# A change to a kernel

A Trainium2 kernel in Tile. Each change is traced through the code before it is run; then its result is given, and at the end why.

## The inputs

From the reference program:

~~~python
D_MODEL = 1024
BATCH = 1
SEQ = 2048
DEPTH = 1
D_MIX = D_MODEL
CONV_CH = D_MIX // 2
CONV_GROUPS = 8
CONV_WIDTH = 31
SB_HEADS = 8
SB_HEAD_DIM = 64
SB_WIDTH = SB_HEADS * SB_HEAD_DIM
Q_BLOCK = 128
D_FF = int(math.ceil((8 * D_MODEL / 3) / 256) * 256)
IN_COLS = 2 * CONV_CH + 3 * SB_WIDTH
EPS = 1e-6
kernel_name = "hymba_conformer_stickbreaking_sandwich"
_drawn_inputs = setup_inputs
def setup_inputs(seed: int = 0) -> dict:
    key = jax.random.key(seed)
    ks = jax.random.split(key, 16)
    nrm = jax.random.normal
    def gain(k, shape):
        return 1.0 + 0.05 * nrm(k, shape, jnp.float32)
    return {
        "x": nrm(ks[0], (BATCH, SEQ, D_MODEL), jnp.float32),
        "g_pre_mix": gain(ks[1], (DEPTH, D_MODEL)),
        "w_in": nrm(ks[2], (DEPTH, D_MODEL, IN_COLS), jnp.float32) * D_MODEL ** -0.5,
        "conv_w": nrm(ks[3], (DEPTH, CONV_WIDTH, 1, CONV_CH), jnp.float32) * CONV_WIDTH ** -0.5,
        "conv_b": 0.02 * nrm(ks[4], (DEPTH, CONV_CH), jnp.float32),
        "conv_ln_g": gain(ks[5], (DEPTH, CONV_CH)),
        "conv_ln_b": 0.02 * nrm(ks[6], (DEPTH, CONV_CH), jnp.float32),
        "attn_norm_g": gain(ks[7], (DEPTH, SB_HEADS, SB_HEAD_DIM)),
        "w_out": nrm(ks[8], (DEPTH, D_MIX, D_MODEL), jnp.float32) * D_MIX ** -0.5,
        "g_post_mix": gain(ks[9], (DEPTH, D_MODEL)),
        "g_pre_ffn": gain(ks[10], (DEPTH, D_MODEL)),
        "w_gate": nrm(ks[11], (DEPTH, D_MODEL, D_FF), jnp.float32) * D_MODEL ** -0.5,
        "w_up": nrm(ks[12], (DEPTH, D_MODEL, D_FF), jnp.float32) * D_MODEL ** -0.5,
        "w_down": nrm(ks[13], (DEPTH, D_FF, D_MODEL), jnp.float32) * D_FF ** -0.5,
        "g_post_ffn": gain(ks[14], (DEPTH, D_MODEL)),
    }
def setup_inputs(seed=0):
    import zlib
    import numpy as np
    out = dict(_drawn_inputs(seed))
    spreads = {}
    factors = {'conv_b': 3.474, 'conv_ln_b': 6.38}
    for name, (base, spread) in spreads.items():
        noise = np.random.default_rng([zlib.crc32(name.encode()), seed]).standard_normal(out[name].shape)
        drawn = base * np.exp(spread * noise) if base else spread * noise
        out[name] = __import__('jax').numpy.asarray(drawn.astype(out[name].dtype))
    for name, factor in factors.items():
        out[name] = (out[name] * factor).astype(out[name].dtype)
    return out
~~~

## The kernel

This version passes the check below. Parts that the changes do not touch are left out, as marked.

~~~python
from contextlib import ExitStack
from itertools import cycle
import concourse.bass as bass
import concourse.tile as tile
from concourse import mybir
from concourse.masks import make_identity
from concourse._compat import with_exitstack
F32 = mybir.dt.float32
F32R = mybir.dt.float32r
BF16 = mybir.dt.bfloat16
AF = mybir.ActivationFunctionType
ALU = mybir.AluOpType
AX = mybir.AxisListType
PSUM = bass.MemoryType.PSUM
DRAM = bass.MemoryType.DRAM
P = 128
S = 2048
D = 1024
KT = D // P
CH = 512
CB = CH // P
NH = 8
DH = 64
FF = 2816
NF = FF // P
G = 512
NG = S // G
TT = G // P
CW = 31
PAD = CW - 1
EPS = 1e-6
NEG = -1e30
NOM = 4
NA = 6
PLAN = (
    ("prep", 0, 6, ("scaled", 0, 0, 0)),
    ("gv", 0, 44),
    ("qkv", 0, 66, ("stats", 1, 1, 1), ("turned", 1, 8, 1)),
    ("prep", 1, 6),
    ("qkv", 1, 66),
    ("gv", 1, 44, ("stats", 2, 0, 1)),
    ("mix", 0, 0),
    ("out", 0, 48, ("turned", 2, 3, 1)),
    ("prep", 2, 6),
    ("qkv", 2, 66, ("residual", 0, 1, 3)),
    ("gv", 2, 44, ("stats", 3, 0, 1)),
    ("mix", 1, 0),
    ("out", 1, 48, ("turned", 3, 3, 1)),
    ("prep", 3, 6),
    ("qkv", 3, 66, ("residual", 1, 1, 3)),
    ("gv", 3, 44),
    ("mix", 2, 0),
    ("out", 2, 48, ("hscaled", 0, 4, 0)),
    ("fprep", 0, 6),
    ("c11", 0, 120, ("residual", 2, 1, 1), ("hscaled", 1, 5, 0), ("tprep", 0, 6, 2), ("hscaled", 2, 19, 0)),
    ("fprep", 2, 6),
    ("c11", 2, 120),
)
ATTN = ((80, 0.0), (832, 1.0))
TAPS = ((50, 0.0), (205, 0.168), (230, 0.25), (385, 0.418), (394, 0.5), (545, 0.668), (558, 0.75), (832, 1.0))
SUMS = ((130, 0.0), (820, 1.0))
def at(line, pos):
    for (x0, y0), (x1, y1) in zip(line, line[1:]):
        if pos < x1:
            return y0 + (y1 - y0) * max(pos - x0, 0) / (x1 - x0)
    return line[-1][1]
LAG = 4
FOLD = 3
BACK = 5
class Side:
    def __init__(self, gen, scale=1.0):
        self.gen = gen
        self.scale = scale
        self.pos = 0.0
        self.wait = None
        self.over = False
    def step(self):
        if self.over or (self.wait is not None and not self.wait()):
            return False
        self.wait = None
        try:
            r = next(self.gen)
        except StopIteration:
            self.over = True
            return False
        if callable(r):
            self.wait = r
        else:
            self.pos += r * self.scale
        return True
    def reach(self, pos):
        while self.pos < pos and self.step():
            pass
def beside(main, total, sides):
    starts = [sd.pos for sd, _ in sides]
    now = 0.0
    for r in main:
        if callable(r):
            while not r():
                if not any([sd.step() for sd, _ in sides]):
                    raise RuntimeError("nothing can go on")
            continue
        now += r / total
        for (sd, end), p0 in zip(sides, starts):
            sd.reach(p0 + (end - p0) * min(now, 1.0))
        yield r
@with_exitstack
def layer_kernel(ctx: ExitStack, tc: tile.TileContext, x, xT, g_pre_mix, w_in, conv_w, conv_b, ln_g, ln_b,
                 attn_g, w_out, g_post_mix, g_pre_ffn, w_gate, w_up, w_down, g_post_ffn, out):
    nc = tc.nc
    cp = ctx.enter_context(tc.tile_pool(name="consts", bufs=1))
    dp = ctx.enter_context(tc.tile_pool(name="scratch", bufs=1, space=DRAM))
    wp = ctx.enter_context(tc.tile_pool(name="weights", bufs=2))
    rp = ctx.enter_context(tc.tile_pool(name="rows", bufs=3))
    sp = ctx.enter_context(tc.tile_pool(name="small", bufs=2))
    mm = ctx.enter_context(tc.tile_pool(name="mm", bufs=2, space=PSUM))
    idr = cp.tile([P, P], F32R, name="idr")
    id32 = idr.bitcast(F32)
    nhalf = cp.tile([P, 8], F32, name="nhalf")
    nc.gpsimd.memset(nhalf, -0.5)
    rstd1 = cp.tile([P, S // P], F32, name="rstd1")
    rstd2 = cp.tile([P, S // P], F32, name="rstd2")
    hd = [dp.tile([P, D], F32, name=f"hd{t}") for t in range(S // P)]
    waiting = []
    def const(pool, name, src, shape):
        t = pool.tile(shape, F32, name=name)
        waiting.append((t, src))
        return t
    def load_consts(n):
        for t, src in waiting[:n]:
            nc.sync.dma_start(t, src)
        del waiting[:n]
    gpm = const(cp, "gpm", g_pre_mix, [P, KT])
    def bank(name):
        return mm.tile([P, G], F32, tag="mm", name=name)
    def ev(name, dt=F32, n=G):
        return rp.tile([P, n], dt, tag="ev", name=name, bufs=4)
    def row(name):
        return rp.tile([P, D], F32, tag="row", name=name, bufs=4)
    def gain(src):
        t = rp.tile([P, D], F32, tag="gain", name="gain", bufs=1)
        nc.sync.dma_start(t, src.partition_broadcast(P))
        return t
    def rstd_of(dst, ss, n, tag="ms"):
        w = dst.shape[-1]
        m = sp.tile([P, 8], F32, tag=tag, name=tag, bufs=4)
        nc.gpsimd.tensor_scalar(m[:, 0:w], ss, 1.0 / n, EPS, ALU.mult, ALU.add)
        nc.gpsimd.tensor_tensor(dst, m[:, 0:w], nhalf[:, 0:w], ALU.pow)
    def rms_of(dst, src):
        ss = sp.tile([P, 1], F32, tag="ss", name="ss", bufs=4)
        nc.scalar.activation(ev("junk", BF16, D), src, AF.Square, accum_out=ss)
        rstd_of(dst, ss, D)
    kept = {}
    def load_w(w, dst=None):
        src, n = w
        H = wp.tile([P, D], F32R, tag="wH", name="wH", bufs=3) if dst is None else dst[0]
        L = wp.tile([P, D], F32R, tag="wL", name="wL", bufs=3) if dst is None else dst[1]
        key = id(src), n
        if key in kept:
# ... lines 160 to 162 left out
        raw = wp.tile([P, D], F32, tag="raw", name="raw")
# ... lines 164 to 166 left out
        kept[key] = [dp.tile([P, D], F32, name=f"w{i}_{len(kept)}") for i in "HL"]
# ... lines 168 to 170 left out
    class Weights:
        def __init__(self, srcs, ahead=2):
            self.srcs = list(srcs)
            self.tiles = []
            self.n = 0
            self.ahead = ahead
        def next(self):
            while len(self.tiles) < min(self.n + 1 + self.ahead, len(self.srcs)):
                self.tiles.append(load_w(self.srcs[len(self.tiles)]))
            self.n += 1
            return self.tiles[self.n - 1]
    def split(ps, H, L):
        nc.scalar.activation(H, ps, AF.Copy)
        nc.vector.tensor_tensor(L, ps, H.bitcast(F32), ALU.subtract)
    def dense(pss, WH, WL, aH, aL):
        for k in range(KT):
            kc = slice(k * P, (k + 1) * P)
            for t, ps in enumerate(pss):
                nc.tensor.matmul(ps, WL[:, kc], aH[t](k), start=k == 0, stop=False)
            for t, ps in enumerate(pss):
                nc.tensor.matmul(ps, WH[:, kc], aH[t](k), start=False, stop=False)
            for t, ps in enumerate(pss):
                nc.tensor.matmul(ps, WH[:, kc], aL[t](k), start=False, stop=k == KT - 1)
    def to_col(rows, k, Hs, Ls, g, banks=bank):
        ps = banks("tps")
        for t in range(TT):
            nc.tensor.transpose(ps[:, t * P:(t + 1) * P], rows[t][:, k * P:(k + 1) * P], id32)
        H = Hs[k // 4][:, k % 4, :]
        nc.scalar.activation(H, ps, AF.Copy, scale=g[:, k:k + 1])
        nc.vector.scalar_tensor_tensor(Ls[k // 4][:, k % 4, :], ps, g[:, k:k + 1], H.bitcast(F32), ALU.mult,
                                       ALU.subtract)
    A = ExitStack()
    M = ExitStack()
    cm = M.enter_context(tc.tile_pool(name="mixed", bufs=1, side="right"))
    cc = ctx.enter_context(tc.tile_pool(name="mixconsts", bufs=1))
    xp = ctx.enter_context(tc.tile_pool(name="acts", bufs=1))
    C = ExitStack()
    fup = C.enter_context(tc.tile_pool(name="sums", bufs=1))
    vp = C.enter_context(tc.tile_pool(name="conv", bufs=1))
    ap = A.enter_context(tc.tile_pool(name="attn", bufs=2))
    pp = A.enter_context(tc.tile_pool(name="psum", bufs=2, space=PSUM))
# ... lines 212 to 220 left out
    msk = cc.tile([P, P], F32, name="msk")
# ... lines 222 to 224 left out
    one = cc.tile([P, 1], F32, name="one")
    nc.gpsimd.memset(one, 1.0)
    gl = []
    for c in range(CB):
        t = vp.tile([P, PAD + G], F32, name=f"glu{c}")
# ... lines 230 to 234 left out
    for g in range(NG):
        for h in range(NH):
            qd[h, g] = dp.tile([2, DH, G], F32R, name=f"qd{h}_{g}")
            kd[h, g] = dp.tile([P, G], F32R, name=f"kd{h}_{g}")
        for p in range(CB):
            vd[p, g] = dp.tile([P, 2, G], F32R, name=f"vd{p}_{g}")
    done = set()
    def need(*what):
        return lambda: all(w in done for w in what)
    xs = {}
    rows = {}
    def scaled(T):
        r = row("xrow")
        nc.sync.dma_start(r, x[T * P:(T + 1) * P, :])
        rs = sp.tile([P, 1], F32, tag="rs", name="rs", bufs=4)
        rms_of(rs, r)
        nc.vector.tensor_scalar(r, r, rs, None, ALU.mult)
        rows[T] = r
    rbs = {}
    def stats(T):
        r = row("xrow")
        nc.sync.dma_start(r, x[T * P:(T + 1) * P, :])
        rms_of(rstd1[:, T:T + 1], r)
        done.add(("stats", T))
    def turned(T):
        g, kp = divmod(T, TT)
        if kp == 0:
# ... lines 262 to 266 left out
            rb = fup.tile([P, G], F32, tag="rb", name="rb")
# ... lines 268 to 273 left out
        rows["x", T] = r
    def hscaled(T):
        assert ("h", T) in done
        r = row("hrow")
        nc.sync.dma_start(r, hd[T])
        nc.vector.tensor_scalar(r, r, rstd2[:, T:T + 1], None, ALU.mult)
        rows["h", T] = r
    def cols(rs, tiles, g, banks=bank):
        for k in range(KT):
            to_col(rs, k, *tiles, g, banks)
            yield 1
    def prep(g):
        xs[g] = xtiles()
        if g == 0:
            idle = cycle(("z", "at"))
            yield from cols([rows[t] for t in range(TT)], xs[g], gpm,
                            lambda name: pp.tile([P, G], F32, tag=next(idle), name=name))
            return
        Hs, Ls = xs[g]
        for k in range(KT):
            r = rows["x", g * TT + k // 2][:, k % 2, :]
            H = Hs[k // 4][:, k % 4, :]
# ... lines 296 to 299 left out
    def xtiles():
        Hs, Ls = [], []
        for hf in range(2):
            H = xp.tile([P, 4, G], F32R, tag="xH", name="xH", bufs=2)
            L = xp.tile([P, 4, G], F32R, tag="xL", name="xL", bufs=2)
            Hs.append(H)
            Ls.append(L)
        return Hs, Ls
    base = {"val": 0, "gate": CB, "q": 2 * CB, "k": 3 * CB, "v": 4 * CB}
    def inproj(g, order):
        Hs, Ls = xs[g]
        aH = [lambda k: Hs[k // 4][:, k % 4, :]]
        aL = [lambda k: Ls[k // 4][:, k % 4, :]]
        wts = Weights([(w_in, base[kind] + c) for kind, c in order])
        sg = None
        later = None
        for kind, c in order:
            ps = bank("inps")
            dense([ps], *wts.next(), aH, aL)
            if later is not None:
                later()
                later = None
            if kind == "gate":
                sg = ev("sg")
                nc.scalar.activation(sg, ps, AF.Sigmoid)
            elif kind == "val":
                if g > 0:
                    yield need(("taps", g - 1, c))
                    nc.gpsimd.tensor_copy(gl[c][:, 0:PAD], gl[c][:, G:G + PAD])
                nc.vector.tensor_tensor(gl[c][:, PAD:PAD + G], ps, sg, ALU.mult)
            elif kind == "v":
                vs = ev("vs")
                nc.scalar.activation(vs, ps, AF.Copy)
                def later(c=c, vs=vs):
                    pt = bank("vps").rearrange("p (t h d) -> p t h d", t=TT, h=2)
                    for t in range(TT):
                        nc.tensor.transpose(pt[:, t, :, :].rearrange("p h d -> p (h d)"), vs[:, t * P:(t + 1) * P],
                                            id32)
                    for h in range(2):
                        vt = ev("vt", F32R)
                        v4 = vt.rearrange("p (t l d) -> p t l d", t=TT, l=2)
                        split(pt[:, :, h, :], v4[:, :, 0, :], v4[:, :, 1, :])
                        nc.sync.dma_start(vd[c, g][:, h, :].bitcast(F32), vt.bitcast(F32))
                    done.add(("v", g, c))
            else:
                H = ev("qkH", F32R)
                L = ev("qkL", F32R)
                split(ps, H, L)
                for h in range(2):
                    hp = slice(h * DH, (h + 1) * DH)
                    if kind == "q":
                        dsts = (qd[2 * c + h, g][0], qd[2 * c + h, g][1])
                    else:
                        dsts = (kd[2 * c + h, g][0:DH, :], kd[2 * c + h, g][DH:P, :])
                    nc.sync.dma_start(dsts[0].bitcast(F32), H[hp, :].bitcast(F32))
                    nc.sync.dma_start(dsts[1].bitcast(F32), L[hp, :].bitcast(F32))
            if kind != "v":
                done.add((kind, g, c))
            yield 1
        if later is not None:
            later()
    conv = {}
    def taps(g):
        if g > 0:
            yield need(("mix", g - 1))
        acc = vp.tile([P, CB, G], F32, tag="acc", name="acc", bufs=1)
        conv[g] = acc
        for c in range(CB):
            yield need(("val", g, c))
            a = pp.tile([P, G], F32, tag="cv", name="cv", bufs=1)
            tc.keep_in_program_order(
                nc.vector.tensor_scalar(a, gl[c][:, 0:G], cw[:, c, 0:1], cb_[:, c:c + 1], ALU.mult, ALU.add))
            yield 1
            for k in range(1, CW):
                to = acc[:, c, :] if k == CW - 1 else a
                tc.keep_in_program_order(
                    nc.vector.scalar_tensor_tensor(to, gl[c][:, k:k + G], cw[:, c, k:k + 1], a, ALU.mult, ALU.add))
                yield 1
            done.add(("taps", g, c))
        for _ in range(LAG):
            yield 3
        yield from convnorm(g)
    def convnorm(g):
        acc = conv[g]
        for t in range(TT):
            ts_ = slice(t * P, (t + 1) * P)
            ps = bank("lps")
            for c in range(CB):
                nc.tensor.transpose(ps[:, c * P:(c + 1) * P], acc[:, c, ts_], id32)
            y = vp.tile([P, CH], F32, tag="cy", name="cy", bufs=1)
            nc.scalar.activation(y, ps, AF.Copy)
            st = sp.tile([P, 6], F32, tag="st", name="st")
            nc.vector.bn_stats(st, y)
            mv = sp.tile([P, 3], F32, tag="mv", name="mv")
            nc.vector.bn_aggr(mv[:, 0:2], st)
            rstd_of(mv[:, 2:3], mv[:, 1:2], 1, "msc")
            nc.vector.scalar_tensor_tensor(y, y, mv[:, 0:1], lng, ALU.subtract, ALU.mult)
            nc.vector.scalar_tensor_tensor(y, y, mv[:, 2:3], lnb, ALU.mult, ALU.add)
            s = vp.tile([P, CH], F32, tag="cs", name="cs", bufs=1)
            nc.scalar.activation(s, y, AF.Sigmoid)
            nc.gpsimd.tensor_tensor(s, y, s, ALU.mult)
            for _ in range(LAG):
                yield 3
            pt = bank("cps").rearrange("p (c t) -> p c t", c=CB)
            for c in range(CB):
                nc.tensor.transpose(pt[:, c, :], s[:, c * P:(c + 1) * P], id32)
            nc.scalar.activation(acc[:, :, ts_], pt, AF.Copy)
        done.add(("conv", g))
    mc = {}
    def mix(g, tiles=None):
        yield need(("conv", g), ("attn", g))
        Hs, Ls = xtiles() if tiles is None else tiles()
        mc[g] = (Hs, Ls)
        for k in range(KT):
            m = conv[g][:, k, :] if k < CB else ma[g, k - CB]
            H = Hs[k // CB][:, k % CB, :]
            nc.scalar.activation(H, m, AF.Copy)
            nc.vector.tensor_tensor(Ls[k // CB][:, k % CB, :], m, H.bitcast(F32), ALU.subtract)
        done.add(("mix", g))
        yield 1
    ma = {}
    def attn(g):
        heads = {}
        def begin(h):
            QH = ap.tile([P, G], F32R, tag="QH", name="QH")
            QL = ap.tile([P, G], F32R, tag="QL", name="QL")
            for i in range(2):
                hp = slice(i * DH, (i + 1) * DH)
                nc.sync.dma_start(QH[hp, :].bitcast(F32), qd[h, g][0].bitcast(F32))
                nc.sync.dma_start(QL[hp, :].bitcast(F32), qd[h, g][1].bitcast(F32))
            return dict(QH=QH, QL=QL, prev=[one] * TT, o=None)
        def fetch(h, c):
            K = ap.tile([P, G], F32R, tag="K", name="K")
            V = ap.tile([P, G], F32R, tag="V", name="V")
            nc.sync.dma_start(K.bitcast(F32), kd[h, c].bitcast(F32))
            nc.sync.dma_start(V.bitcast(F32), vd[h // 2, c][:, h % 2, :].bitcast(F32))
            return dict(h=h, c=c, K=K, V=V, A=[])
        def scores(u, j):
# ... lines 438 to 440 left out
            K = u["K"]
            z = pp.tile([P, G], F32, tag="z", name="z")
# ... lines 443 to 447 left out
            om = ap.tile([P, G + 1], F32, tag="om", name="om", bufs=NOM)
            nc.gpsimd.tensor_copy(om[:, G:G + 1], hd_["prev"][j])
            nc.scalar.activation(om[:, G - w:G], z[:, 0:w], AF.Sigmoid, scale=-0.125)
            a = ap.tile([P, G], F32, tag="A", name="A", bufs=NA)
# ... lines 452 to 455 left out
            pv = sp.tile([P, 1], F32, tag="pv", name="pv", bufs=8)
# ... lines 457 to 460 left out
        def values(u, b):
            hd_ = heads[u["h"]]
            diag = u["c"] == g
            if hd_["o"] is None:
                hd_["o"] = pp.tile([P, G], F32, tag="o", name="o", bufs=1)
            o = hd_["o"]
            q0 = b * P if diag else 0
            pt = pp.tile([P, G], F32, tag="at", name="at")
            for j in range(q0 // P, TT):
                nc.tensor.transpose(pt[:, j * P:(j + 1) * P], u["A"][j][:, b * P:(b + 1) * P], id32)
            TH = ap.tile([P, G], F32R, tag="TH", name="TH")
            TL = ap.tile([P, G], F32R, tag="TL", name="TL")
# ... lines 473 to 478 left out
        def fold_halves(h):
            p = h // 2
            if h % 2 == 0:
                ot = ap.tile([P, TT, 2, DH], F32, tag="ot", name="ot", bufs=1)
# ... lines 483 to 485 left out
            pf = pp.tile([P, TT, 2, DH], F32, tag="at", name="pf")
# ... lines 487 to 489 left out
            if h % 2 == 1:
                o3 = ot.rearrange("p t h d -> p (t h) d")
                sq = ap.tile([P, 2 * TT, DH], F32, tag="oT", name="sq", bufs=1)
                nc.scalar.activation(sq, o3, AF.Square)
                ss = sp.tile([P, 2, 8], F32, tag="ss8", name="ss8")
# ... lines 495 to 497 left out
        def back(h):
            p = h // 2
            ot = pair[p]
            pt = pp.tile([P, G], F32, tag="at", name="po")
            for j in range(TT):
                nc.tensor.transpose(pt[:, j * P:(j + 1) * P], ot[:, j, :, :].rearrange("p h d -> p (h d)"), id32)
            m = cm.tile([P, G], F32, tag=f"ma{p}", name="ma", bufs=2)
            nc.scalar.activation(m, pt, AF.Copy, scale=ag[:, p:p + 1])
            ma[g, p] = m
# ... lines 507 to 509 left out
        for n in range(len(units) + 1):
# ... lines 511 to 530 left out
            if last is not None and last["c"] == 0:
                h = last["h"]
                oT = ap.tile([P, G], F32, tag="oT", name="oT", bufs=1)
# ... lines 534 to 539 left out
        for _, fn, a in later:
# ... lines 541 to 545 left out
    def outproj(g, rows_, n=2):
        Hs, Ls = mc[g]
        wts = Weights([(w_out, n) for n in range(KT)])
        for e in range(2):
            es = slice(e * G, (e + 1) * G)
            for kp in range(0, CB, n):
                ws = [wts.next() for _ in range(n)]
                for t in range(TT):
                    us = slice(t * P, (t + 1) * P)
                    ps = bank("ops")
                    for i in range(2 * n):
                        k = 2 * kp + i
                        H, L = (h[k // CB][:, k % CB, us] for h in (Hs, Ls))
                        WH, WL = (m[:, i % 2 * G:(i % 2 + 1) * G] for m in ws[i // 2])
                        nc.tensor.matmul(ps, L, WH, start=i == 0, stop=False)
                        nc.tensor.matmul(ps, H, WH, start=False, stop=False)
                        nc.tensor.matmul(ps, H, WL, start=False, stop=i == 2 * n - 1)
                    if kp == 0:
                        nc.scalar.activation(rows_[t][:, es], ps, AF.Copy)
                    else:
                        nc.vector.tensor_tensor(rows_[t][:, es], ps, rows_[t][:, es], ALU.add)
                    if t % 2 or n == 1 and t == TT - 1:
                        yield 1 / (1 + (n == 1))
        ys[g] = rows_
        done.add(("out", g))
    def big():
        t = [cm.tile([P, 2, D], F32, tag="big", name="big", bufs=2) for _ in range(2)]
        return [t[i // 2][:, i % 2, :] for i in range(TT)]
    gpo = []
    def residual(T, keep=False):
        g, t = divmod(T, TT)
        if t == 0:
            gpo.append(gain(g_post_mix))
        y = ys[g][t]
        r = [ev("xr2") for _ in range(2)]
        for e in range(2):
            nc.sync.dma_start(r[e], x[T * P:(T + 1) * P, e * G:(e + 1) * G])
        rs = sp.tile([P, 1], F32, tag="rs", name="rs", bufs=4)
        rms_of(rs, y)
        nc.vector.scalar_tensor_tensor(y, y, rs, gpo[-1], ALU.mult, ALU.mult)
        for e in range(2):
            es = slice(e * G, (e + 1) * G)
            nc.gpsimd.tensor_tensor(y[:, es], y[:, es], r[e], ALU.add)
        nc.sync.dma_start(hd[T], y)
        rms_of(rstd2[:, T:T + 1], y)
        done.add(("h", T))
# ... lines 592 to 594 left out
    HF = NF // 2
    add, sub, mult = ALU.add, ALU.subtract, ALU.mult
    W = (w_gate, w_up)
    def two(t):
        return t[:, 0:G], t[:, G:2 * G]
    def four(t):
        return [t[:, i, :] for i in range(4)]
    def f32(t):
        return t.bitcast(F32)
    def matmul(ps, a, b, **flags):
        return nc.tensor.matmul(ps, a, b, skip_group_check=True, **flags)
    stored = {}
    def store(t, *key):
        stored[key] = dp.tile([P, t.shape[-1]], F32, name="_".join(str(k) for k in key))
        nc.sync.dma_start(stored[key], t)
    fx = {}
    def ffn_in(g):
        Hs, Ls = fx[g] = xtiles()
        for k in range(KT):
            to_col([rows["h", g * TT + t] for t in range(TT)], k, Hs, Ls, gpf)
            for i, ts in enumerate((Hs, Ls)):
                store(f32(ts[k // 4][:, k % 4, :]), "fx", g, k, i)
            yield 1
    def c11(g):
        Hs, Ls = fx[g]
        wts = Weights([(w, j) for j in range(HF) for w in W], 1)
        for j in range(HF):
            ws = [wts.next(), wts.next()]
            pss = [bank("c11") for _ in W]
            for hf in range(2):
                for i, ps in enumerate(pss):
                    WH, WL = ws[i]
                    for k in range(4):
                        kc = slice((4 * hf + k) * P, (4 * hf + k + 1) * P)
                        matmul(ps, WL[:, kc], Hs[hf][:, k, :], start=hf == 0 and k == 0, stop=False)
                        matmul(ps, WH[:, kc], Hs[hf][:, k, :], start=False, stop=False)
                        matmul(ps, WH[:, kc], Ls[hf][:, k, :], start=False, stop=k == 3)
                    c = ev("c")
                    nc.scalar.activation(c, ps, AF.Copy)
                    store(c, "c11", g, i, j, hf)
                    yield 0.5
    def sums():
        def piece(w, j, e):
            t = fup.tile([P, G], F32, tag="sum", name="sum", bufs=3)
            nc.sync.dma_start(t, w[j][:, e * G:(e + 1) * G])
            return t
        def combine(c, a, b, op, *key):
            nc.gpsimd.tensor_tensor(c, a, b, op)
            store(c, *key)
        for j in range(HF):
            for i, w in enumerate(W):
                a21, a22, a11 = piece(w, j + HF, 0), piece(w, j + HF, 1), piece(w, j, 0)
                combine(a22, a21, a22, add, "S", i, j, 5)
                yield 1
                combine(a21, a21, a11, sub, "S", i, j, 7)
                yield 1
                combine(a11, a22, a11, sub, "S", i, j, 6)
                yield 1
                a12 = piece(w, j, 1)
                combine(a12, a12, a11, sub, "S", i, j, 3)
                yield 1
        for j in range(HF):
            b12, b11, b22 = piece(w_down, j, 1), piece(w_down, j, 0), piece(w_down, j + HF, 1)
            combine(b11, b12, b11, sub, "wd", 5, j)
            yield 1
            combine(b12, b12, b22, sub, "wd", 7, j)
            yield 1
            combine(b22, b22, b11, sub, "wd", 6, j)
            yield 1
            b21 = piece(w_down, j + HF, 0)
            combine(b21, b21, b22, sub, "wd", 4, j)
            yield 1
    def input_sums(g, k, tmp):
        def turn(k, name):
            ps = bank(name)
            for t in range(TT):
                nc.tensor.transpose(ps[:, t * P:(t + 1) * P], rows["h", (g + 1) * TT + t][:, k * P:(k + 1) * P], id32)
            return ps
        def piece(k, i):
            t = ev("piece")
            nc.sync.dma_start(t, stored["fx", g, k, i])
            return t
        def halves(n, t):
            H, L = ev("bH", F32R), ev("bL", F32R)
            nc.scalar.activation(H, t, AF.Copy)
            nc.vector.tensor_tensor(L, t, f32(H), sub)
            store(f32(H), "B", g, n, k, 0)
            store(f32(L), "B", g, n, k, 1)
        lo, hi = gpf[:, k:k + 1], gpf[:, k + 4:k + 5]
        t1, b22, t3 = tmp
        p12, p22 = turn(k, "b12"), turn(k + 4, "b22")
        nc.scalar.activation(b22, p22, AF.Copy, scale=hi)
        nc.vector.scalar_tensor_tensor(t1, p12, lo, piece(k, 0), mult, sub)
        nc.vector.scalar_tensor_tensor(t3, p12, lo, b22, mult, sub)
        nc.gpsimd.tensor_tensor(t1, t1, piece(k, 1), sub)
        halves(3, b22)
        halves(5, t1)
        halves(7, t3)
        nc.gpsimd.tensor_tensor(b22, b22, t1, sub)
        halves(6, b22)
        nc.vector.tensor_tensor(t1, piece(k + 4, 0), b22, sub)
        nc.vector.tensor_tensor(t1, t1, piece(k + 4, 1), add)
        halves(4, t1)
    tmp_ = []
    def tprep(T):
        g, k = divmod(T, TT)
        if k == 0:
            t = cm.tile([P, 2, D], F32, tag="big", name="tmp", bufs=2)
            tmp_[:] = [t[:, i // 2, i % 2 * G:(i % 2 + 1) * G] for i in range(3)]
        input_sums(g, k, tmp_)
    qkv = [(kind, c) for c in range(CB) for kind in ("q", "k", "v")]
    gv = [(kind, c) for c in range(CB) for kind in ("gate", "val")]
    def chain(gens):
        for gen in gens:
            yield from gen
    attn_s = Side(chain(attn(g) for g in range(NG)), 1 / (8 * NH * P * sum(16 * g + 10 for g in range(NG))))
    taps_s = Side(chain(taps(g) for g in range(NG)), 1 / (NG * (CB * CW + LAG * 3 * (1 + TT))))
    sums_s = Side(sums(), 1 / (12 * HF))
    fns = {"prep": (prep, 8), "qkv": (lambda g: inproj(g, qkv), 12), "gv": (lambda g: inproj(g, gv), 8),
           "out": (lambda g: outproj(g, big()), 8), "mix": (mix, 1), "fprep": (ffn_in, 8), "c11": (c11, 2 * HF)}
    quick = {"scaled": scaled, "stats": stats, "turned": turned, "hscaled": hscaled, "residual": residual,
             "tprep": tprep}
    sides = ((attn_s, ATTN), (taps_s, TAPS), (sums_s, SUMS))
    pos = 0
    for name, g, cost, *mid in PLAN:
        fn, total = fns[name]
        pos += cost
        todo = []
        for what, q, first, every in mid:
            todo += [(first + every * t, t, quick[what], q * TT + t) for t in range(TT)]
        todo.sort(key=lambda e: e[0])
        def due(n):
            while todo and n >= todo[0][0]:
                _, _, f_, q = todo.pop(0)
                f_(q)
        due(0)
        load_consts(1)
        n = 0
        gen = fn(g)
        for r in beside(gen, total, [(sd, at(line, pos)) for sd, line in sides]):
            n += r
            due(n)
            if name != "prep":
                load_consts(9)
            if attn_s.over and taps_s.over:
                break
        due(1e9)
    while any([sd.step() for sd, _ in sides]):
        pass
    assert all(sd.over for sd, _ in sides)
    A.close()
    with ExitStack() as E:
        ep = E.enter_context(tc.tile_pool(name="late", bufs=1, reuse_waits="tile"))
        fb = E.enter_context(tc.tile_pool(name="fpsum", bufs=6, space=PSUM, reuse_waits="tile"))
        def gu(name):
            return fb.tile([P, G], F32, tag="gu", name=name)
        def operand(*slots, dt=F32R):
            return [pool.tile([P, 4, G], dt, tag=tag, name=f"{tag}_", bufs=2 if pool is xp else 1)
                    for pool, tag in slots]
        e = [(ep, f"e{i}") for i in range(6)]
        x2 = [(xp, "xH"), (xp, "xL")]
        def late():
            ts = operand(*e[0:4])
            return ts[0:2], ts[2:4]
        for _ in mix(NG - 1, late):
            pass
        for r in gen:
            pass
        for r in outproj(NG - 1, big()):
            pass
        free = [t[:, 0:G] for t in gl] + [vp.tile([P, CH], F32, tag=n, name=n, bufs=1) for n in ("cy", "cs")]
        free += four(vp.tile([P, CB, G], F32, tag="acc", name="accf", bufs=1))
        free += [fup.tile([P, G], F32, tag="rb", name="rbf")]
        free += [fup.tile([P, G], F32, tag="sum", name="sumf", bufs=3) for _ in range(3)]
        free += [lng, lnb]
        s1_, c_, u_ = cycle(free[0:2]), cycle(free[2:4]), cycle(free[4:8])
        gs, us, tmp = cycle(free[8:12]), cycle(free[12:15]), free[13:16]
        def product(ps, n, A, B, start):
            (AH, AL), (BH, BL) = A[n], B[n]
            for k in range(4):
                kc = slice(k * P, (k + 1) * P)
                for a, b, first, last in ((AL, BH, k == 0, False), (AH, BH, False, False), (AH, BL, False, k == 3)):
                    tc.keep_in_program_order(
                        matmul(ps, a[:, kc], b[:, k, :], start=start and first, stop=last))
        def operands(g, slots):
            B = {}
            for n, sl in slots:
                B[n] = operand(*sl)
                for i, t in enumerate(B[n]):
                    for k in range(4):
                        nc.sync.dma_start(f32(t[:, k, :]), stored["B", g, n, k, i])
            return B
        def weights(i, j, A):
            ra = row("a22")
            nc.sync.dma_start(ra[:, 0:G], W[i][j + HF][:, G:2 * G])
            raws = []
            for ns in ((6, 5), (7, 3)):
                r = wp.tile([P, D], F32, tag="raw", name="raw")
                for t, n in zip(two(r), ns):
                    nc.sync.dma_start(t, stored["S", i, j, n])
                raws.append((r, ns))
            h = rp.tile([P, D], F32R, tag="row", name="a22h", bufs=4)
            H, L = two(h)
            nc.scalar.activation(H, ra[:, 0:G], AF.Copy)
            nc.vector.tensor_tensor(L, ra[:, 0:G], f32(H), sub)
            A[4] = H, L
            for r, ns in raws:
                yield
                H = wp.tile([P, D], F32R, tag="wH", name="wH", bufs=3)
                L = wp.tile([P, D], F32R, tag="wL", name="wL", bufs=3)
                nc.scalar.activation(H, r, AF.Copy)
                nc.gpsimd.tensor_tensor(L, r, f32(H), sub)
                A[ns[0]], A[ns[1]] = zip(two(H), two(L))
        u = {}
        def gated(at, c):
            s = next(gs)
            nc.scalar.activation(s, c, AF.Sigmoid)
            nc.vector.tensor_tensor(s, c, s, mult)
            u[at] = s
        def times_up(at, c):
            nc.vector.tensor_tensor(u[at], c, u[at], mult)
        def hidden(g, j):
            a11, a12, a21, a22 = u[1, 1], u[2, 1], u[1, 2], u[2, 2]
            s1, s2, s4 = (next(us) for _ in range(3))
            nc.vector.tensor_tensor(s1, a21, a22, add)
            nc.vector.tensor_tensor(s2, s1, a11, sub)
            nc.vector.tensor_tensor(a21, a21, a11, sub)
            nc.vector.tensor_tensor(s4, a12, s2, sub)
            for n, t in ((1, a11), (2, a12), (4, a22), (5, s1), (6, s2), (7, a21), (3, s4)):
                store(t, "u", g, n, j)
        blocks = [(i, j) for j in range(HF) for i in range(2)]
        def fetch_first(g, i, j):
            ts = next(s1_), next(c_)
            for hf, t in enumerate(ts):
                nc.sync.dma_start(t, stored["c11", g, i, j, hf])
            return ts
        def five(g, B, todo):
            A, A1 = {}, {}
            for _ in weights(*blocks[0], A):
                pass
            first = fetch_first(g, *blocks[0])
            for n, (i, j) in enumerate(blocks):
                A1 = {}
                ahead = weights(*blocks[n + 1], A1) if n + 1 < len(blocks) else iter(())
                out = times_up if i else gated
                s1, c = first
                b2, b3 = gu("b2"), gu("b3")
                next(ahead, None)
                if n + 1 < len(blocks):
                    first = fetch_first(g, *blocks[n + 1])
                product(b2, 6, A, B, True)
                u2 = next(u_)
                nc.vector.tensor_tensor(u2, b2, s1, add)
                product(b3, 5, A, B, True)
                out((1, 1), c)
                next(ahead, None)
                product(b2, 7, A, B, False)
                u3 = next(u_)
                nc.vector.tensor_tensor(u3, b2, s1, add)
                nc.vector.tensor_tensor(u3, b3, u3, add)
                out((2, 2), u3)
                product(b3, 3, A, B, False)
                next(ahead, None)
                nc.vector.tensor_tensor(b3, b3, u2, add)
                out((1, 2), b3)
                product(b2, 4, A, B, False)
                nc.vector.tensor_tensor(b2, b2, s1, add)
                out((2, 1), b2)
                if i:
                    hidden(g, j)
                A = A1
                for fn, *args in todo.get(n, ()):
                    fn(*args)
        B = operands(0, [(6, x2), (5, x2), (7, e[4:6]), (3, e[0:2]), (4, e[2:4])])
        todo = {}
        for t in range(TT):
            todo[t] = [(residual, (NG - 1) * TT + t, True)]
            todo[t + TT + 1] = [(input_sums, NG - 2, t, tmp)]
        R = []
        B2 = {}
        def second():
            M.close()
            R.append(ctx.enter_context(tc.tile_pool(name="ffnt", bufs=1, side="right", reuse_waits="tile")))
            r = [(R[0], f"t{i}") for i in range(4)]
            B2.update(operands(NG - 2, [(6, r[0:2]), (5, r[2:4])]))
        todo[2 * TT + 1] = [(second,)]
        five(0, B, todo)
        B2.update(operands(NG - 2, [(7, e[4:6]), (3, e[0:2]), (4, e[2:4])]))
        five(NG - 2, B2, {})
        r = [(R[0], f"t{i}") for i in range(4)]
        hl, x5 = operand(*x2), operand(*x2)
        raw_ = operand(*r[0:2], dt=F32)
        wr, ur = (cycle(four(t)) for t in raw_)
        wHr, wLr, uHr, uLr = (cycle(four(t)) for t in (*hl, *x5))
        c11s, s1s, u2s, u3s = (four(t) for t in operand(*r[2:4], *e[4:6], dt=F32))
        hrows = [t[:, i:i + 2, :].rearrange("p a t -> p (a t)") for t in operand(*e[0:4], dt=F32) for i in (0, 2)]
        gm = gain(g_post_ffn)
        junk = free[0]
        def fetch(g, n, j):
            w, t = next(wr), next(ur)
            plain = {1: (j, 0), 2: (j + HF, 0), 3: (j + HF, 1)}
            if n in plain:
                f, c = plain[n]
                nc.sync.dma_start(w, w_down[f][:, c * G:(c + 1) * G])
            else:
                nc.sync.dma_start(w, stored["wd", n, j])
            nc.sync.dma_start(t, stored["u", g, n, j])
            WH, WL, UH, UL = (next(r) for r in (wHr, wLr, uHr, uLr))
            nc.scalar.activation(WH, w, AF.Copy)
# ... lines 904 to 908 left out
        def squares(T, c, t, eng=nc.gpsimd):
            g, q = T // (2 * TT), T % (2 * TT)
            if g not in ss:
                ss[g] = sp.tile([P, 2, 8], F32, tag="ss8", name="ss")
            nc.scalar.activation(junk, t, AF.Square, scale=D ** -0.5, accum_out=ss[g][:, c, q:q + 1])
            eng.tensor_tensor(t, t, gm[:, c * G:(c + 1) * G], mult)
        def finish(T, r, cs):
            ms = sp.tile([P, 1], F32, tag="msf", name="msf", bufs=4)
            g, q = T // (2 * TT), T % (2 * TT)
            nc.gpsimd.tensor_scalar(ms, ss[g][:, 0, q:q + 1], ss[g][:, 1, q:q + 1], EPS, add, add)
            rs = sp.tile([P, 1], F32, tag="rs", name="rs", bufs=4)
            nc.gpsimd.tensor_tensor(rs, ms, nhalf[:, 0:1], ALU.pow)
            for (c, t) in enumerate(cs):
                cs_ = slice(c * G, (c + 1) * G)
                nc.vector.scalar_tensor_tensor(r[:, cs_], t, rs, r[:, cs_], mult, add)
            nc.sync.dma_start(out[T * P:(T + 1) * P, :], r)
        LASTJ = 3
        slots = [(g, n, j) for g in (0, NG - 2) for n in (1, 2, 6, 7, 4, 5, 3) for j in range(HF)]
        got = []
        jobs = []
        new = cycle((lambda: [gu("dps") for _ in range(TT)],
                     lambda: [gu("dps"), gu("dps"), bank("dps"), bank("dps")]))
        pss = None
        def slot(i, t, ps):
            g, n, j = slots[i]
            WH, WL, UH, UL = got[i]
            tc_ = slice(t * P, (t + 1) * P)
            for a, b, first, last in ((UL, WH, n in (1, 6, 5) and j == 0, False), (UH, WH, False, False),
                                      (UH, WL, False, j == HF - 1)):
                tc.keep_in_program_order(matmul(ps, a[:, tc_], b, start=first, stop=last))
        for i, (g, n, j) in enumerate(slots):
            TA, TB = g * TT, (g + 1) * TT
# ... lines 941 to 986 left out
    def cols(w):
        w = w.reshape(KT, P, -1, P)
        return np.ascontiguousarray(w.transpose(2, 1, 0, 3)).reshape(-1, P, D)
    def halves(w):
        w = w.reshape(CB, 2, P, 2, G)
        return np.ascontiguousarray(w.transpose(3, 0, 2, 1, 4)).reshape(-1, P, D)
    def part(v):
        return np.ascontiguousarray(v.reshape(-1, P).T)
# ... lines 995 to 1012 left out
def kernel(**inputs):
# ... lines 1014 to 1020 left out
    for name, a in _layout(inputs):
        a = _np.ascontiguousarray(a)
        arrays[f"in_{name}_dram"] = a
        args.append(nc.dram_tensor(f"in_{name}_dram", a.shape, _mybir.dt.from_np(a.dtype), kind="ExternalInput").ap())
    args.append(nc.dram_tensor("out_0_dram", (S, D), _mybir.dt.float32, kind="ExternalOutput").ap())
# ... lines 1026 to 1030 left out
~~~

## The check

Each version is built for the chip and then run in the instruction-level simulator with its race detector on. The run must end, and the outputs must be finite and agree with the reference within bounds. A version can fail by a data race, a semaphore race, a deadlock, NaN or inf, wrong values, a read of memory that it has not written, or a refusal by the build. The simulator fills memory that was never written with NaN and refuses most reads of bytes that still belong to an earlier tile. Tile gives a tile its slot at its first write; tiles of one tag take their slots in the order in which the code first writes them, while other ready work may be reordered; a deadlock over slots is found when the kernel is built.

## Change 1, to the kernel above

~~~diff
--- before.py
+++ after.py
@@ -48,23 +48,27 @@
     ("out", 1, 48, ("turned", 3, 3, 1)),
     ("prep", 3, 6),
     ("qkv", 3, 66, ("residual", 1, 1, 3)),
-    ("gv", 3, 44),
+    ("gv", 3, 44, ("hscaled", 0, 4, 0)),
+    ("fprep", 0, 6),
+    ("c11", 0, 120, ("hscaled", 1, 1, 0), ("tprep", 0, 4, 4)),
     ("mix", 2, 0),
-    ("out", 2, 48, ("hscaled", 0, 4, 0)),
-    ("fprep", 0, 6),
-    ("c11", 0, 120, ("residual", 2, 1, 1), ("hscaled", 1, 5, 0), ("tprep", 0, 6, 2), ("hscaled", 2, 19, 0)),
+    ("out", 2, 48),
+    ("residual", 2, 0),
+    ("hscaled", 2, 0),
     ("fprep", 2, 6),
     ("c11", 2, 120),
 )
-ATTN = ((80, 0.0), (832, 1.0))
-TAPS = ((50, 0.0), (205, 0.168), (230, 0.25), (385, 0.418), (394, 0.5), (545, 0.668), (558, 0.75), (832, 1.0))
-SUMS = ((130, 0.0), (820, 1.0))
+ATTN = ((100, 0.0), (842, 1.0))
+TAPS = ((50, 0.0), (205, 0.168), (228, 0.25), (240, 0.25), (380, 0.418), (392, 0.5), (400, 0.5), (535, 0.668),
+        (555, 0.75), (690, 0.75), (838, 1.0))
+SUMS = ((250, 0.0), (830, 1.0))
 def at(line, pos):
     for (x0, y0), (x1, y1) in zip(line, line[1:]):
         if pos < x1:
             return y0 + (y1 - y0) * max(pos - x0, 0) / (x1 - x0)
     return line[-1][1]
 LAG = 4
+TAPLAG = 8
 FOLD = 3
 BACK = 5
 class Side:
@@ -376,7 +380,7 @@
                     nc.vector.scalar_tensor_tensor(to, gl[c][:, k:k + G], cw[:, c, k:k + 1], a, ALU.mult, ALU.add))
                 yield 1
             done.add(("taps", g, c))
-        for _ in range(LAG):
+        for _ in range(TAPLAG):
             yield 3
         yield from convnorm(g)
     def convnorm(g):
@@ -604,9 +608,9 @@
     def matmul(ps, a, b, **flags):
         return nc.tensor.matmul(ps, a, b, skip_group_check=True, **flags)
     stored = {}
-    def store(t, *key):
+    def store(t, *key, eng=nc.sync):
         stored[key] = dp.tile([P, t.shape[-1]], F32, name="_".join(str(k) for k in key))
-        nc.sync.dma_start(stored[key], t)
+        eng.dma_start(stored[key], t)
     fx = {}
     def ffn_in(g):
         Hs, Ls = fx[g] = xtiles()
@@ -631,39 +635,49 @@
                         matmul(ps, WH[:, kc], Ls[hf][:, k, :], start=False, stop=k == 3)
                     c = ev("c")
                     nc.scalar.activation(c, ps, AF.Copy)
-                    store(c, "c11", g, i, j, hf)
+                    store(c, "c11", g, i, j, hf, eng=nc.scalar)
                     yield 0.5
     def sums():
         def piece(w, j, e):
             t = fup.tile([P, G], F32, tag="sum", name="sum", bufs=3)
             nc.sync.dma_start(t, w[j][:, e * G:(e + 1) * G])
             return t
+        late = []
         def combine(c, a, b, op, *key):
             nc.gpsimd.tensor_tensor(c, a, b, op)
-            store(c, *key)
+            late.append((c, *key))
+        def flush(n):
+            while len(late) > n:
+                store(*late.pop(0))
         for j in range(HF):
             for i, w in enumerate(W):
                 a21, a22, a11 = piece(w, j + HF, 0), piece(w, j + HF, 1), piece(w, j, 0)
+                yield 1
                 combine(a22, a21, a22, add, "S", i, j, 5)
                 yield 1
                 combine(a21, a21, a11, sub, "S", i, j, 7)
-                yield 1
                 combine(a11, a22, a11, sub, "S", i, j, 6)
                 yield 1
+                flush(0)
                 a12 = piece(w, j, 1)
+                yield 1
                 combine(a12, a12, a11, sub, "S", i, j, 3)
                 yield 1
+                flush(0)
         for j in range(HF):
             b12, b11, b22 = piece(w_down, j, 1), piece(w_down, j, 0), piece(w_down, j + HF, 1)
+            yield 1
             combine(b11, b12, b11, sub, "wd", 5, j)
             yield 1
             combine(b12, b12, b22, sub, "wd", 7, j)
-            yield 1
             combine(b22, b22, b11, sub, "wd", 6, j)
             yield 1
+            flush(0)
             b21 = piece(w_down, j + HF, 0)
+            yield 1
             combine(b21, b21, b22, sub, "wd", 4, j)
             yield 1
+            flush(0)
     def input_sums(g, k, tmp):
         def turn(k, name):
             ps = bank(name)
@@ -708,10 +722,17 @@
         for gen in gens:
             yield from gen
     attn_s = Side(chain(attn(g) for g in range(NG)), 1 / (8 * NH * P * sum(16 * g + 10 for g in range(NG))))
-    taps_s = Side(chain(taps(g) for g in range(NG)), 1 / (NG * (CB * CW + LAG * 3 * (1 + TT))))
-    sums_s = Side(sums(), 1 / (12 * HF))
+    taps_s = Side(chain(taps(g) for g in range(NG)), 1 / (NG * (CB * CW + 3 * (TAPLAG + LAG * TT))))
+    sums_s = Side(sums(), 1 / (15 * HF))
     fns = {"prep": (prep, 8), "qkv": (lambda g: inproj(g, qkv), 12), "gv": (lambda g: inproj(g, gv), 8),
            "out": (lambda g: outproj(g, big()), 8), "mix": (mix, 1), "fprep": (ffn_in, 8), "c11": (c11, 2 * HF)}
+    def each(fn):
+        def gen(g):
+            for t in range(TT):
+                fn(g * TT + t)
+                yield 1
+        return gen
+    fns["residual"], fns["hscaled"] = (each(residual), TT), (each(hscaled), TT)
     quick = {"scaled": scaled, "stats": stats, "turned": turned, "hscaled": hscaled, "residual": residual,
              "tprep": tprep}
     sides = ((attn_s, ATTN), (taps_s, TAPS), (sums_s, SUMS))
@@ -767,8 +788,8 @@
         free += [fup.tile([P, G], F32, tag="rb", name="rbf")]
         free += [fup.tile([P, G], F32, tag="sum", name="sumf", bufs=3) for _ in range(3)]
         free += [lng, lnb]
-        s1_, c_, u_ = cycle(free[0:2]), cycle(free[2:4]), cycle(free[4:8])
-        gs, us, tmp = cycle(free[8:12]), cycle(free[12:15]), free[13:16]
+        s1_, c_, u_ = cycle(free[0:2]), cycle(free[2:3]), cycle(free[3:6])
+        gs, us = cycle(free[6:12]), cycle(free[12:15])
         def product(ps, n, A, B, start):
             (AH, AL), (BH, BL) = A[n], B[n]
             for k in range(4):
@@ -820,56 +841,77 @@
             nc.vector.tensor_tensor(s2, s1, a11, sub)
             nc.vector.tensor_tensor(a21, a21, a11, sub)
             nc.vector.tensor_tensor(s4, a12, s2, sub)
-            for n, t in ((1, a11), (2, a12), (4, a22), (5, s1), (6, s2), (7, a21), (3, s4)):
-                store(t, "u", g, n, j)
+            late.extend((t, "u", g, n, j)
+                        for n, t in ((1, a11), (4, a22), (7, a21), (2, a12), (5, s1), (6, s2), (3, s4)))
+        late = []
+        def flush(n):
+            for _ in range(min(n, len(late))):
+                store(*late.pop(0))
         blocks = [(i, j) for j in range(HF) for i in range(2)]
-        def fetch_first(g, i, j):
-            ts = next(s1_), next(c_)
-            for hf, t in enumerate(ts):
-                nc.sync.dma_start(t, stored["c11", g, i, j, hf])
-            return ts
         def five(g, B, todo):
-            A, A1 = {}, {}
-            for _ in weights(*blocks[0], A):
+            NB = len(blocks)
+            class Block:
+                def __init__(self, n):
+                    self.n = n
+                    self.i, self.j = blocks[n]
+                    self.A = {}
+                    self.ahead = weights(*blocks[n], self.A)
+                    next(self.ahead)
+                    self.s1 = next(s1_)
+                    nc.sync.dma_start(self.s1, stored["c11", g, self.i, self.j, 0])
+                def mul(self, ps, n, start):
+                    product(ps, n, self.A, B, start)
+                    flush(2)
+                def first(self):
+                    self.b2 = gu("b2")
+                    self.mul(self.b2, 6, True)
+                    self.u2 = next(u_)
+                    nc.vector.tensor_tensor(self.u2, self.b2, self.s1, add)
+            b = Block(0)
+            for _ in b.ahead:
                 pass
-            first = fetch_first(g, *blocks[0])
-            for n, (i, j) in enumerate(blocks):
-                A1 = {}
-                ahead = weights(*blocks[n + 1], A1) if n + 1 < len(blocks) else iter(())
-                out = times_up if i else gated
-                s1, c = first
-                b2, b3 = gu("b2"), gu("b3")
-                next(ahead, None)
-                if n + 1 < len(blocks):
-                    first = fetch_first(g, *blocks[n + 1])
-                product(b2, 6, A, B, True)
-                u2 = next(u_)
-                nc.vector.tensor_tensor(u2, b2, s1, add)
-                product(b3, 5, A, B, True)
+            b.first()
+            for n in range(NB):
+                out = times_up if b.i else gated
+                c = next(c_)
+                nc.sync.dma_start(c, stored["c11", g, b.i, b.j, 1])
+                b3 = gu("b3")
+                b.mul(b3, 5, True)
+                nxt = Block(n + 1) if n + 1 < NB else None
                 out((1, 1), c)
-                next(ahead, None)
-                product(b2, 7, A, B, False)
+                b.mul(b.b2, 7, False)
                 u3 = next(u_)
-                nc.vector.tensor_tensor(u3, b2, s1, add)
+                nc.vector.tensor_tensor(u3, b.b2, b.s1, add)
                 nc.vector.tensor_tensor(u3, b3, u3, add)
                 out((2, 2), u3)
-                product(b3, 3, A, B, False)
-                next(ahead, None)
-                nc.vector.tensor_tensor(b3, b3, u2, add)
+                if nxt:
+                    next(nxt.ahead)
+                    nxt.first()
+                b.mul(b3, 3, False)
+                if nxt:
+                    next(nxt.ahead, None)
+                nc.vector.tensor_tensor(b3, b3, b.u2, add)
                 out((1, 2), b3)
-                product(b2, 4, A, B, False)
-                nc.vector.tensor_tensor(b2, b2, s1, add)
-                out((2, 1), b2)
-                if i:
-                    hidden(g, j)
-                A = A1
+                b.mul(b.b2, 4, False)
+                nc.vector.tensor_tensor(b.b2, b.b2, b.s1, add)
+                out((2, 1), b.b2)
+                if b.i:
+                    hidden(g, b.j)
+                b = nxt
                 for fn, *args in todo.get(n, ()):
                     fn(*args)
+            flush(9)
         B = operands(0, [(6, x2), (5, x2), (7, e[4:6]), (3, e[0:2]), (4, e[2:4])])
         todo = {}
+        tmp = []
+        def tprep2(k):
+            if k == 0:
+                t = rp.tile([P, D], F32, tag="gain", name="tmp", bufs=1)
+                tmp.extend([*two(t), free[15]])
+            input_sums(NG - 2, k, tmp)
         for t in range(TT):
             todo[t] = [(residual, (NG - 1) * TT + t, True)]
-            todo[t + TT + 1] = [(input_sums, NG - 2, t, tmp)]
+            todo[2 * t + TT + 1] = [(tprep2, t)]
         R = []
         B2 = {}
         def second():
@@ -877,7 +919,7 @@
             R.append(ctx.enter_context(tc.tile_pool(name="ffnt", bufs=1, side="right", reuse_waits="tile")))
             r = [(R[0], f"t{i}") for i in range(4)]
             B2.update(operands(NG - 2, [(6, r[0:2]), (5, r[2:4])]))
-        todo[2 * TT + 1] = [(second,)]
+        todo[3 * TT] = [(second,)]
         five(0, B, todo)
         B2.update(operands(NG - 2, [(7, e[4:6]), (3, e[0:2]), (4, e[2:4])]))
         five(NG - 2, B2, {})
~~~

### Trace

1. Hunks in order.
- PLAN moves `hscaled 0` into gv 3, then `fprep 0` and `c11 0` ahead of `mix 2`/`out 2`; `residual 2` and `hscaled 2` become plan steps. Tags row, big, xH/xL, mm, ma.
- ATTN, TAPS, SUMS lines move; TAPLAG=8 replaces one LAG.
- `store` takes `eng`; c11 stores go through nc.scalar.
- `sums` defers stores through a local `late`; tag sum, 3 slots.
- Side scales; `each` wrappers.
- `free` is repartitioned: s1 0:2, c 2:3, u 3:6, gs 6:12, us 12:15.
- `hidden` queues stores; `five` becomes a Block pipeline: gu, wH/wL, raw, row.
- tmp comes from tag gain plus free[15]; todo keys change.

2. Plan, rows. `hscaled` asserts `("h", T) in done`. Residual 0 ran in qkv 2 and residual 1 in qkv 3 at n = 1, 4, 7, 10 of 12. Hscaled 0 is in gv 3 and hscaled 1 in c11 0, both later. Residual 2 follows out 2, which sets `ys[g] = rows_`; hscaled 2 follows it. The asserts hold. Tag row has 4 slots: x rows 12..15 end in prep 3, h0..3 end in fprep 0, h4..7 are taken at n≥1 of c11 0 and read by tprep at n=4, 8, 12, 16 of 22. h8..11 come after that. No row is displaced early.

3. Does the moved c11 0 collide in xH/xL or big? xs[3] is last read in gv 3, then fx[0] takes both slots of each tag through c11 0, then mc[2], then fx[2]: strictly sequential. Big has 2 slots: ys[1] ends with residual 1 in qkv 3; tprep's tmp takes one; `big()` for out 2 takes two after tprep's last use; out 3 takes two after residual 2. Sequential as well.

4. Can the Python schedule stall? Positions: gv 3 ends at 560, c11 0 at 686, out 2 at 734, c11 2 at 860. `taps(3)` yields `need(("mix", 2))`, and TAPS is flat at 0.75 from 555 to 690. Mix 2 needs conv 2 and attn 2; `beside` steps the sides while the need is false, and neither conv 2 nor attn 2 needs mix 2. Conv 2 needs mix 1 (position 396) and val 2. Gv 3 needs taps 2, which can proceed. Attn 2 ends near fraction 78/136 = 0.574 of attn's work. Tag ma has 2 slots: ma[3,p] reuses ma[1,p], freed by mix 1, while ma[2,p] lives. No stall. Attn's internals are partly left out; its start is only later (100 against 80).

5. Totals: taps yields 4·31 + 8·3 + 4·4·3 = 196 per group, matching `CB * CW + 3 * (TAPLAG + LAG * TT)`. Sums gives 5+5 per j and 5 per w_down j, so 15·11. Both match.

6. mm banks: tprep takes two banks while c11 holds two with yields in between. Does it enter mid-block? Each j yields 4×0.5 = 2, so n = 4, 8, 12, 16 fall on j boundaries, with both `pss` finished. Convnorm 3 can fall inside c11 2. Its transpose would wait for a slot while the c11 matmuls into banks first written before it write tiles that already own theirs; those are ready work and not pinned by `keep_in_program_order`, so they can go ahead. Convnorm's only pinned neighbours are the vector taps, which finish before it. No cycle is visible.

7. c11 stores through nc.scalar: a plain SBUF to DRAM copy from the ACT queue. The Trainium skill's DMA page lists plain transfers from SP/ACT as HWDGE, with no cast here (F32 to F32). The later read is of the same DRAM tile, so Tile orders it.

8. Sums: does deferral store a changed value or block a slot? First trip: a21, a22, a11 fill 3 slots; a22=a21+a22, a21=a21−a11, a11=a22−a11; none changes again before `flush(0)`. That flush precedes `piece(w, j, 1)`, whose fourth tile needs one of the three slots, released after its tile's store. a12 is then flushed before the next three. For w_down, b11, b12, b22 are each written once, flushed, then b21. The key set is unchanged and the local `late` does not touch the outer one.

9. Name `late`: the outer scope has `def late()` and afterwards `late = []`. `mix(NG - 1, late)` is run to its end before the rebinding, so it gets the function; `hidden` and `flush` run later and see the list.

10. free indices: gl 0–3, cy 4, cs 5, accf 6–9, rb 10, sum 11–13, lng 14, lnb 15. The new ranges do not overlap; free[15] serves tmp only, and convnorm no longer needs lnb. First write among the sum tiles is now free[12] (hidden, block 1) before free[11] (gs sixth use, block 2). Slots go at first write and three tiles have three slots, so the inverted order costs nothing.

11. u_ of three: u2(0)=3, u3(0)=4, u2(1)=5, u3(1)=3, u2(2)=4. u2(0) is read by `tensor_tensor(b3, b3, b.u2, add)` in block 0, before u3(1); u3(0) is consumed before u2(2). s1 of two: s1(n+2) loads in block n+1, after s1(n)'s last read. c of one: loaded at block start, consumed by `out((1, 1), c)`.

12. gs of six against deferred stores. j=0 uses 6,7,8,9; j=1 uses 10,11,6,7. Slot 6 (a11 of j=0) is overwritten at block 2's `(1, 2)`. Before that, block 2's `mul(b3,5)` flushed a11, a22; `mul(b2,7)` a21, a12; `nxt.first` s1, s2; `mul(b3,3)` s4. All seven precede it. j=2 uses 8,9,10,11 with the same margin. us is rewritten at the next hidden, two blocks on. On the last trip, n=21, seven items remain and `flush(9)` takes them with its `min`.

13. Weights timing. `next(self.ahead)` does row/raw/A[4]; the second next gives A[6], A[5]; the third A[7], A[3]. Block 0 exhausts it. In block n, nxt's second next precedes `nxt.first()`, which needs A[6]; the third precedes block n+1's product 7. wH of three: n uses s0, s1; n+1 takes s2, then s0, whose products 6 and 5 of n are already issued. Raw of two: n's pair was consumed in block n−1. Row of four: ra, h of n and n+1; n+2's are coded after product 4 of n. At n=21 nxt is None and every use is guarded.

14. PSUM: b2(n), b3(n), b2(n+1) live in 6 gu banks. Product 6 starts b2, 7 and 4 add; 5 starts b3, 3 adds. The sums are the former ones: u2=b2+s1, u3=b3+b2+s1, b3+u2, b2+s1. Each tile has its own bank, so `start` in b2(n+1) clears no open group: the skill's PSUM page has first_mm clear one whole bank. Each vector op has one PSUM input.

15. tmp in tag gain (bufs=1): g_post_mix's tile is last read by residual at n=3; tprep2 runs at 5, 7, 9, 11, `second` at 12; `gm` comes after both fives. Residual's keep lines and the store into rows["h", 12+t] are left out; all four calls precede n=5. `second` loads stored B after all four k, and `M.close()` follows the last read of those rows. No lnb or gain conflict.

16. Weighing: no fault found. The riskiest new access is the reuse of gs slot 6 under a deferred store, closed by `flush(2)` in `mul`, which empties the queue before that write. Second is convnorm's bank inside c11 2. A pass is forecast, with remaining doubt about slot scheduling in the build.

Verdict before the run: it passes the check (chance of passing: 86 in 100).

### Result

The version passed the check.

## Why change 1 passed

A near version deadlocked:

~~~text
DeadlockException: Deadlock detected!
Tile gain_17330 (needed by I-17331, InstDMACopy from kernel.py::146) is waiting for a slot of tag 'gain' (without tag= or offset=, a tile's tag is its name) of pool 'rows' (bufs=1); all of that tag's slots are held by gain_15575.
Tile b12_14002 (needed by I-14003, InstMatmult from kernel.py::685) is waiting for a slot of tag 'mm' of pool 'mm' (bufs=2); all of that tag's slots are held by c11_13966, c11_13967.
Tile raw_14369 (needed by I-14370, InstDMACopy from kernel.py::168) is waiting for a slot of tag 'raw' (without tag= or offset=, a tile's tag is its name) of pool 'weights' (bufs=2); all of that tag's slots are held by raw_14207, raw_14217.
[cut]
~~~

From that version to this one:

~~~diff
--- before.py
+++ after.py
@@ -51,5 +51,5 @@
     ("gv", 3, 44, ("hscaled", 0, 4, 0)),
     ("fprep", 0, 6),
-    ("c11", 0, 120, ("hscaled", 1, 1, 0), ("tprep", 0, 3, 5)),
+    ("c11", 0, 120, ("hscaled", 1, 1, 0), ("tprep", 0, 4, 4)),
     ("mix", 2, 0),
     ("out", 2, 48),
~~~

The place where the near version broke is the `mm` tag, `bufs=2`, during `c11 0`. Each `j` takes both slots as `pss`, yields 0.5 four times, and reads the banks last at the second `hf`. `input_sums` first takes two more banks, `b12` and `b22`. With `("tprep", 0, 4, 4)` it runs at n = 4, 8, 12, 16, all whole multiples of 2, so both banks have had their last read coded before it.

The near version's `("tprep", 0, 3, 5)` gives 3, 8, 13, 18. At n = 3, `j` = 1 has done only `hf` = 0. The message matches: `b12_14002` waits for a slot of `mm` "held by c11_13966, c11_13967".

The cycle likely closes through tag `ev` (`bufs=4`), which the cut message does not show. The last read of each `c11` bank writes `c = ev("c")`. In the code that follows the `bH` and `bL` tiles of `input_sums`, which need `b12` and `b22`. The rule, stated with the check, is that tiles of one tag are first written in code order; so `c` waits for `bH`, `bH` for `b12`, and `b12` for `c`. The `gain` and `raw` waits are likely downstream. The passing kernel's `("tprep", 0, 6, 2)` gave 6, 8, 10, 12, also even.

On a chip. No chip run of this version is shown, and a pass in the simulator leaves that open.

The trace in hindsight. The forecast was right, and step 6 decided it: it asked whether tprep enters mid-block and closed that with n = 4, 8, 12, 16 on `j` boundaries. Step 6 weighed only the banks and left out the shared `ev` tag, the likely closing edge of the near version's cycle. Its claim that convnorm can wait inside `c11 2` still fits, since the printed `convnorm` takes no `ev` tile. Step 16 ranked the gs slot 6 reuse as riskiest; the near run puts the sharper edge at tprep's bank timing. The pass settles the doubt about slot scheduling in the build. Step 4 rested partly on left-out lines of attn, and step 15 on those of residual.

To carry over. When a plan entry moves a helper that takes slots of a full PSUM tag, count the yields to see whether it lands between a running block's first write and last read. Check also whether that last read writes a tag the helper shares.
